# A change to a kernel

A Trainium2 kernel in raw Bass. Each change is traced through the code before it is run; then its result is given, and at the end why.

## The inputs

From the reference program:

~~~python
D_MODEL = 1024
BATCH = 1
SEQ = 512
DEPTH = 2
PLE_DIM = 256
HEAD_DIM = 64
DA_HEADS = 4
DA_V = 2 * HEAD_DIM
DA_QK = DA_HEADS * 2 * HEAD_DIM
DA_WIDTH = DA_HEADS * DA_V
MLA_HEADS = 8
MLA_NOPE = 64
MLA_ROPE = 32
MLA_V = 64
MLA_Q_RANK = 256
MLA_KV_RANK = 128
MLA_WIDTH = MLA_HEADS * MLA_V
SW_HEADS = 8
SW_KV_HEADS = 2
SW_GROUP = SW_HEADS // SW_KV_HEADS
SW_WINDOW = 128
SW_WIDTH = SW_HEADS * HEAD_DIM
N_BRANCHES = 3
REL_BUCKETS = 32
REL_MAX_DIST = 128
BIAS_HEADS = DA_HEADS + SW_HEADS
Q_BLOCK = 128
ROPE_THETA = 10000.0
EPS = 1e-6
NEG = -1e30
IN_SIZES = (DA_QK, DA_QK, DA_WIDTH, DA_WIDTH,
            MLA_Q_RANK, MLA_KV_RANK, MLA_ROPE, MLA_WIDTH,
            SW_HEADS * HEAD_DIM, SW_KV_HEADS * HEAD_DIM, SW_KV_HEADS * HEAD_DIM, SW_WIDTH,
            N_BRANCHES * D_MODEL)
IN_TOTAL = sum(IN_SIZES)
N_A_LAYERS = DEPTH // 2
N_B_LAYERS = DEPTH - N_A_LAYERS
RMS_EPS = 1e-6
RET_HEADS = D_MODEL // 256
RET_QK_DIM = D_MODEL // RET_HEADS
RET_CHUNK = 128
def setup_inputs(seed=0):
    out = dict(first_inputs(seed))
    for name, value in second_inputs(seed + 1).items():
        if name != "x":
            out[name + "_2"] = value
    return out
def setup_inputs(seed=0):
    import zlib
    import numpy as np
    out = dict(_drawn_inputs(seed))
    spreads = {}
    factors = {'mla_q_norm': 3.226,
     'sw_sinks': 3.552,
     'ret_gn_gain_2': 4.827,
     'kv_norm_2': 5.278,
     'norm_mix_post_2': 4.051,
     'norm_ffn_pre_2': 3.164,
     'norm_ffn_post_2': 4.727,
     'ffn_conv_b_2': 4.657}
    for name, (base, spread) in spreads.items():
        noise = np.random.default_rng([zlib.crc32(name.encode()), seed]).standard_normal(out[name].shape)
        drawn = base * np.exp(spread * noise) if base else spread * noise
        out[name] = __import__('jax').numpy.asarray(drawn.astype(out[name].dtype))
    for name, factor in factors.items():
        out[name] = (out[name] * factor).astype(out[name].dtype)
    return out
~~~

## The kernel

This version passes the check below. Parts that the changes do not touch are left out, as marked.

~~~python
import math
from contextlib import ExitStack, contextmanager
import numpy as np
import concourse.bass as bass
from concourse import mybir
F32 = mybir.dt.float32
F32R = mybir.dt.float32r
I32 = mybir.dt.int32
ALU = mybir.AluOpType
ACT = mybir.ActivationFunctionType
P = 128
SEQ = 512
QT = SEQ // P
D = 1024
KT = D // P
DEPTH = 2
HEAD = 64
# ... lines 18 to 20 left out
FT = DFF // P
FH = FT // 2
# ... lines 23 to 26 left out
LOWEST = -3.0e38
RING = 2
SLOT = 12
LBANKS = 4
S0, TURN, OUTB = 4, 6, 7
# ... lines 32 to 47 left out
STREAM = []
for _l in range(DEPTH):
# ... lines 50 to 56 stand in the diff
    "hi_done", "lo_done", "chunk_done",
    "dve_step", "act_step",
# ... lines 59 to 64 stand in the diff
    "stage_pe", "stage_act", "stage_dve",
    "stage_loads", "stored", "waits_passed",
)
CREDITS = {"chunk_done": RING, "lo_done": RING, "evicted": LBANKS, "scored": 2, "turned": 4,
# ... lines 69 to 82 left out
    def up(self, name, n=1):
        self.k[name] = self.k.get(name, 0) + n
# ... lines 85 to 87 left out
    def one(self, name):
        return self.add(name, 1)
    def at(self, name, plus=0):
        value = self.base.get(name, 0) + self.k.get(name, 0) + plus
        assert not isinstance(value, int) or value > 0, (name, value)
        return value
    def turns(self, n, body):
        before, c0 = dict(self.k), self.c
        body(0)
        per = {s: v - before.get(s, 0) for s, v in self.k.items()}
# ... lines 98 to 157 left out
def two_stacks_kernel(nc, d, out):
    scratch = nc.dram_tensor("bias_vectors", (2, BHEADS, RV), F32, kind="Internal").ap()
    copies = nc.dram_tensor("bias_copies", (BHEADS, P, RV), F32, kind="Internal").ap()
    with ExitStack() as ctx:
        sems = {n: ctx.enter_context(nc.semaphore(n)) for n in SEMAPHORES}
# ... lines 163 to 166 left out
        HH = sb("h_hi", [P, KT, SEQ], F32R)
        HL = sb("h_lo", [P, KT, SEQ], F32R)
# ... lines 169 to 172 left out
        COLS = sb("columns", [P, 2])
        ID = sb("ident", [P, P])
        ONES = sb("ones", [P, P])
        RSTD = sb("rstd", [P, SEQ])
        RSTD2 = sb("rstd2", [P, SEQ])
        VAR = sb("var", [P, SEQ])
        TA = sb("ta", [P, SEQ])
        TB = sb("tb", [P, SEQ])
        TC = sb("tc", [P, SEQ])
# ... lines 182 to 185 left out
        def at(name, shape, offset, dt=F32):
            size = int(np.prod(shape[1:])) * 4
            assert offset + size <= arena_bytes, (name, offset + size, arena_bytes)
            return nc.alloc_sbuf_tensor_at(name, shape, dt, offset=base + offset)
        T1 = SEQ * 4
        ZH = at("zo_hi", [P, 12, SEQ], 0, F32R)
        ZL = at("zo_lo", [P, 12, SEQ], 12 * T1, F32R)
# ... lines 193 to 219 left out
        BDA = at("bias_da", [P, 4, SEQ], o + 22 * T1)
        BSW = at("bias_sw", [P, 4, SEQ], o + 26 * T1)
# ... lines 222 to 243 left out
        M2 = at("m2", [P, KT, SEQ], 2 * FT * T1)
        SQ2 = at("sq2", [P, KT, SEQ], 0)
# ... lines 246 to 260 stand in the diff
              at("dil_mask2", [P, SEQ], 53 * T1)]
        PERM = at("perm_sb", [P, P], 51 * T1 + T1 // 2)
        DF = RSTD2
        MX, NM, DEN, ES, RC1, SINK, ST, NST, LAMC, SUBG = 0, 8, 16, 24, 32, 40, 48, 50, 56, 58
        def sm(c, n=1):
            return SM[:, c:c + n]
# ... lines 267 to 269 left out
        banks = [ctx.enter_context(nc.psum_tensor(f"bank{b}", [P, SEQ], F32)) for b in range(8)]
        block = ctx.enter_context(nc.Block())
        @block.sync
        def _(sp):
# ... lines 274 to 290 left out
                def pair(i):
                    load(w, width, 2 * i)
                    load(w, width, 2 * i + 1)
# ... lines 294 to 338 left out
        def run(e):
# ... lines 340 to 362 left out
            stage("retout", e.linear, 2, RH, RL, M2)
            stage("post_ret", e.postnorm, M2, SQ2, "mixpost0")
            for l in range(DEPTH):
# ... lines 366 to 372 stand in the diff
                stage(f"down{l}", e.linear, 2, FHI, FLO, M2)
                stage(f"postffn{l}", e.postnorm, M2, SQ2, f"ffnpost{l}")
# ... lines 375 to 381 stand in the diff
        @block.tensor
        def _(pe):
            t = Tally(pe)
            class Programs:
                mine, stage = "stage_pe", 0
# ... lines 387 to 398 left out
                    pe.wait_ge(sems["operand"], t.at("operand"))
# ... lines 400 to 405 left out
                def products(self, bank, tile, width, hi, lo, k, start, stop):
                    slot = t.c % RING
                    w = slice(tile * P, (tile + 1) * P)
                    pe.matmul(banks[bank][:], WH[slot][:, w], hi[:, k, :], start=start, stop=False)
                    pe.matmul(banks[bank][:], WH[slot][:, w], lo[:, k, :], start=False, stop=False)
                    return pe.matmul(banks[bank][:], WL[slot][:, w], hi[:, k, :], start=False, stop=stop)
                def begin(self):
                    t.up("lo_done")
                    pe.wait_ge(sems["lo_done"], t.at("lo_done", CREDITS["lo_done"]))
                def finish(self, ins):
                    ins.then_inc(sems["chunk_done"], t.one("chunk_done"))
                    t.c += 1
                def bank_free(self, of=LBANKS):
                    t.up("evicted")
                    pe.wait_ge(sems["evicted"], t.at("evicted", LBANKS - of))
# ... lines 421 to 426 left out
                def sums(self, bank, n, src, name="squared"):
                    for k in range(n):
                        t.up(name)
                        pe.wait_ge(sems[name], t.at(name))
                        ins = pe.matmul(banks[bank][:], ONES[:], src(k), start=(k == 0), stop=(k == n - 1))
                    ins.then_inc(sems["summed"], t.one("summed"))
                def prenorm(self, targets, sq):
# ... lines 434 to 442 stand in the diff
                        self.whole(j % LBANKS)
                    pe.wait_ge(sems["evicted"], t.at("evicted", LBANKS))
# ... lines 445 to 449 left out
                def attention(self, kind, l):
                    def s_unit(i, m):
                        kb, n = key_blocks(kind, i)
# ... lines 453 to 455 left out
                        pe.wait_ge(sems["scored"], t.at("scored"))
# ... lines 457 to 463 left out
                        ins.then_inc(sems["s_ready"], t.one("s_ready"))
                    def t_unit(u, i):
                        _, n = key_blocks(kind, i)
                        t.up("probs")
                        pe.wait_ge(sems["probs"], t.at("probs"))
                        t.up("pt_copied")
                        pe.wait_ge(sems["pt_copied"], t.at("pt_copied"))
                        for b in range(n):
                            ins = pe.transpose(banks[TURN][:, b * P:(b + 1) * P], SS[u % 4][:, b * P:(b + 1) * P], ID[:])
                        ins.then_inc(sems["turned"], t.one("turned"))
                    def pv_unit(n_unit, i, m):
                        kb, n = key_blocks(kind, i)
                        pe.wait_ge(sems["pt_copied"], t.at("pt_copied", CREDITS["pt_copied"]))
# ... lines 477 to 503 left out
                            pe.wait_ge(sems["evicted"], t.at("evicted", LBANKS - (1 if kind == "da" else 3)))
                            self.turn_v(VF)
                            t.up("v_token")
                            pe.wait_ge(sems["v_token"], t.at("v_token"))
                        pe.wait_ge(sems["evicted"], t.at("evicted", LBANKS))
                        t.up("o_used")
                        pe.wait_ge(sems["o_used"], t.at("o_used"))
# ... lines 511 to 528 left out
                def gates(self, l):
                    def body(it):
                        for j in range(6):
# ... lines 532 to 534 left out
                            for k in range(KT):
                                self.products(g, k, 12, HH, HL, k, k == 0, k == KT - 1)
                            for k in range(4):
# ... lines 538 to 544 stand in the diff
                            for c in range(parts):
# ... lines 546 to 551 stand in the diff
                def ple(self, l):
                    t.up("operand", 10)
                    pe.wait_ge(sems["operand"], t.at("operand"))
# ... lines 555 to 565 left out
                    def body(it):
                        for j in range(2):
                            self.whole(2 * j)
                            self.whole(2 * j + 1)
                    t.turns(FT // 2, body)
                def retention(self):
                    def body(h):
# ... lines 573 to 576 left out
                            pe.wait_ge(sems["evicted"], t.at("evicted", LBANKS))
                            if j:
                                pe.wait_ge(sems["v_token"], t.at("v_token"))
# ... lines 580 to 582 left out
                        pe.wait_ge(sems["rotated"], t.at("rotated"))
# ... lines 584 to 586 left out
                                pe.wait_ge(sems["operand"], t.at("operand"))
# ... lines 588 to 591 left out
                            ins.then_inc(sems["s_ready"], t.one("s_ready"))
                        t.up("operand", 2)
                        pe.wait_ge(sems["operand"], t.at("operand"))
                        pe.wait_ge(sems["v_token"], t.at("v_token"))
# ... lines 596 to 607 left out
                            ins = pe.matmul(banks[S0][:], ONES[:], RY[:, e, :], start=(e == 0), stop=(e == 3))
                        ins.then_inc(sems["small"], t.one("small"))
# ... lines 610 to 681 stand in the diff
        @block.scalar
        def _(act):
            t = Tally(act)
            def hi_part():
# ... lines 686 to 701 left out
            class Programs:
# ... lines 703 to 709 left out
                def setup(self):
                    act.sem_inc(sems["pt_copied"], 1)
# ... lines 712 to 721 left out
                    act.wait_ge(sems["operand"], t.at("operand"))
                    act.dma_start(scratch[0], RVF[:]).then_inc(sems["scratch"], t.add("scratch", 16))
                    act.dma_start(scratch[1], RVW[:]).then_inc(sems["scratch"], t.add("scratch", 16))
# ... lines 725 to 728 left out
                    std()
# ... lines 730 to 739 stand in the diff
                    self.v_out(CV[:])
                    t.up("operand")
                    act.wait_ge(sems["operand"], t.at("operand"))
# ... lines 743 to 745 left out
                def attention(self, kind, l):
                    def e_unit(u, m):
                        _, n = key_blocks(kind, UNITS[u][0])
                        t.up("scored")
                        act.wait_ge(sems["scored"], t.at("scored", CREDITS["scored"]))
                        if kind == "sw":
                            act.activation(sm(ES + u), sm(ST + m), ACT.Exp, bias=sm(NM + u)).then_inc(sems["act_step"], t.one("act_step"))
                        act.activation(SS[u % 4][:, 0:n * P], SS[u % 4][:, 0:n * P], ACT.Exp, bias=sm(NM + u), accum_out=sm(DEN + u)).then_inc(sems["exped"], t.one("exped"))
# ... lines 754 to 756 left out
                        act.wait_ge(sems["turned"], t.at("turned", CREDITS["turned"]))
                        t.up("pv_done")
                        act.wait_ge(sems["pv_done"], t.at("pv_done"))
                        act.copy(PT[n_unit % 2][:, 0:n * P], banks[TURN][:, 0:n * P]).then_inc(sems["pt_copied"], t.one("pt_copied"))
# ... lines 761 to 786 left out
                def gates(self, l):
                    def body(it):
                        for j in range(6):
                            hi_part()
                            t.up("gate_in")
                            act.wait_ge(sems["gate_in"], t.at("gate_in"))
# ... lines 793 to 799 stand in the diff
                    t.turns(4, body)
                def ple(self, l):
                    def body(it):
                        for j in range(2):
                            hi_part()
                            t.up("chunk_done")
                            act.wait_ge(sems["chunk_done"], t.at("chunk_done", CREDITS["chunk_done"]))
                            act.activation((TA, TB)[j][:], banks[2 * j][:], ACT.Sigmoid).then_inc(sems["gate"], t.one("gate"))
# ... lines 808 to 811 left out
                    def body(it):
                        for j in range(2):
                            hi_part()
                            hi_part()
                            t.up("gate_in")
                            act.wait_ge(sems["gate_in"], t.at("gate_in"))
                            act.activation(GL[j][:], CO[j][:], ACT.Gelu_apprx_tanh).then_inc(sems["gate"], t.one("gate"))
# ... lines 819 to 844 left out
                def dilated(self):
                    def e_unit(u):
                        t.up("scored")
                        act.wait_ge(sems["scored"], t.at("scored", CREDITS["scored"]))
                        w = dil_width(UNITS[u][0])
                        act.activation(DP[u % 2][:, 0:w], DP[u % 2][:, 0:w], ACT.Exp, bias=sm(NM + u), accum_out=sm(DEN + u)).then_inc(sems["exped"], t.one("exped"))
                    def c_unit(u):
                        i, m = UNITS[u]
                        for g in range(3):
                            _, n = key_blocks("sw" if g == 0 else "da", i)
                            t.up("turned")
                            act.wait_ge(sems["turned"], t.at("turned", CREDITS["turned"]))
                            if g == 0:
# ... lines 858 to 874 stand in the diff
        @block.vector
        def _(dve):
            t = Tally(dve)
            def lo_part():
                if t.c >= len(WIDTH):
                    return
                slot, n = t.c % RING, WIDTH[t.c] * P
                t.up("hi_done")
                dve.wait_ge(sems["hi_done"], t.at("hi_done"))
                dve.tensor_tensor(WL[slot][:, 0:n], RAW[slot][:, 0:n], WH[slot][:, 0:n].bitcast(F32), ALU.subtract).then_inc(sems["lo_done"], t.one("lo_done"))
                t.c += 1
            def passed():
                dve.sem_inc(sems["waits_passed"], 1)
            def signal(name):
                dve.sem_inc(sems[name], 1)
                t.up(name)
            def chunk():
                t.up("chunk_done")
                dve.wait_ge(sems["chunk_done"], t.at("chunk_done", CREDITS["chunk_done"]))
            def split(hi, lo, src):
                dve.tensor_copy(hi, src).then_inc(sems["dve_step"], t.one("dve_step"))
                dve.wait_ge(sems["dve_step"], t.at("dve_step"))
                dve.tensor_tensor(lo, src, hi.bitcast(F32), ALU.subtract).then_inc(sems["dve_step"], t.one("dve_step"))
                dve.wait_ge(sems["dve_step"], t.at("dve_step"))
# ... lines 899 to 904 left out
                dve.reciprocal(dst[:], VAR[:]).then_inc(sems["dve_step"], t.one("dve_step"))
                dve.wait_ge(sems["dve_step"], t.at("dve_step"))
            class Programs:
# ... lines 908 to 917 left out
                    dve.memset(ONES[:], 1.0).then_inc(sems["dve_step"], t.one("dve_step"))
                    dve.wait_ge(sems["dve_step"], t.at("dve_step"))
# ... lines 920 to 922 left out
                    dve.memset(TAB[BUCKETS:BUCKETS + 1, :], 1.0).then_inc(sems["operand"], t.one("operand"))
                    dve.wait_ge(sems["operand"], t.at("operand"))
                    dve.tensor_copy(ANG[:], POSI[:]).then_inc(sems["dve_step"], t.one("dve_step"))
                    dve.wait_ge(sems["dve_step"], t.at("dve_step"))
                    dve.tensor_scalar(ANG[:], ANG[:], COLS[:, 0:1], None, ALU.mult).then_inc(sems["dve_step"], t.one("dve_step"))
                    dve.wait_ge(sems["dve_step"], t.at("dve_step"))
                    dve.tensor_scalar(TC[:], ANG[:], 1.0 / (2 * math.pi), None, ALU.mult).then_inc(sems["dve_step"], t.one("dve_step"))
                    dve.wait_ge(sems["dve_step"], t.at("dve_step"))
                    dve.tensor_scalar(TC[:], TC[:], MAGIC, None, ALU.add).then_inc(sems["dve_step"], t.one("dve_step"))
                    dve.wait_ge(sems["dve_step"], t.at("dve_step"))
                    dve.tensor_scalar(TC[:], TC[:], -MAGIC, None, ALU.add).then_inc(sems["dve_step"], t.one("dve_step"))
                    dve.wait_ge(sems["dve_step"], t.at("dve_step"))
                    for part in (TWO_PI_A, TWO_PI_B, TWO_PI_C):
                        dve.scalar_tensor_tensor(ANG[:], TC[:], -part, ANG[:], ALU.mult, ALU.add).then_inc(sems["dve_step"], t.one("dve_step"))
                        dve.wait_ge(sems["dve_step"], t.at("dve_step"))
                    dve.tensor_scalar(TB[:], ANG[:], math.pi / 2, None, ALU.add).then_inc(sems["dve_step"], t.one("dve_step"))
                    dve.wait_ge(sems["dve_step"], t.at("dve_step"))
# ... lines 940 to 1063 left out
                    def evict(dst, bank, s=None):
                        if s is None:
                            dve.tensor_tensor(dst, banks[bank][:], RSTD[:], ALU.mult).then_inc(sems["evicted"], t.one("evicted"))
                            dve.wait_ge(sems["evicted"], t.at("evicted", CREDITS["evicted"]))
                        else:
                            dve.scalar_tensor_tensor(dst, banks[bank][:], s, RSTD[:], ALU.mult, ALU.mult).then_inc(sems["evicted"], t.one("evicted"))
                            dve.wait_ge(sems["evicted"], t.at("evicted", CREDITS["evicted"]))
# ... lines 1071 to 1156 left out
                def gates(self, l):
                    def body(it):
                        for j in range(6):
                            b, g, T_ = j % 3, 2 * (j % 2), (TA, TB)[j % 2]
# ... lines 1161 to 1165 left out
                            if b == 0:
                                dve.tensor_tensor(TC[:], T_[:], banks[g + 1][:], ALU.mult).then_inc(sems["evicted"], t.one("evicted"))
                                dve.wait_ge(sems["evicted"], t.at("evicted", CREDITS["evicted"]))
                            else:
                                dve.tensor_tensor(T_[:], T_[:], banks[g + 1][:], ALU.mult).then_inc(sems["evicted"], t.one("evicted"))
                                dve.wait_ge(sems["evicted"], t.at("evicted", CREDITS["evicted"]))
                                dve.tensor_tensor(TC[:], TC[:], T_[:], ALU.add).then_inc(sems["dve_step"], t.one("dve_step"))
                                dve.wait_ge(sems["dve_step"], t.at("dve_step"))
                            if b == 2:
# ... lines 1175 to 1181 stand in the diff
                                lo_part()
                                chunk()
                            n = bass.ds(2 * it + j, 1)
                            dve.tensor_copy(m[:, n, :].rearrange("p o n -> p (o n)"), banks[j][:]).then_inc(sems["evicted"], t.one("evicted"))
                    t.turns(4, body)
                def ple(self, l):
                    for k in range(KT):
                        dve.tensor_copy(HH[:, k, :], X[:, k, :]).then_inc(sems["dve_step"], t.one("dve_step"))
# ... lines 1190 to 1241 left out
                def retention(self):
                    t.up("stage_loads", 48)
                    dve.wait_ge(sems["stage_loads"], t.at("stage_loads"))
                    def body(h):
# ... lines 1246 to 1286 left out
                        for e in range(4):
                            T_ = (TA, TB)[e % 2]
# ... lines 1289 to 1293 left out
                            dve.scalar_tensor_tensor(TC[:], RY[:, e, :], gn, RSTD2[:], ALU.mult, ALU.mult).then_inc(sems["dve_step"], t.one("dve_step"))
# ... lines 1295 to 1297 left out
                            dve.tensor_tensor(TC[:], TC[:], T_[:], ALU.mult).then_inc(sems["dve_step"], t.one("dve_step"))
                            dve.wait_ge(sems["dve_step"], t.at("dve_step"))
                            n = bass.ds(4 * h + e, 1)
                            split(RH[:, n, :].rearrange("p o n -> p (o n)"), RL[:, n, :].rearrange("p o n -> p (o n)"), TC[:])
                    t.turns(RET_HEADS, body)
# ... lines 1303 to 1375 stand in the diff
def tiles(w, columns):
    columns = np.asarray(columns)
# ... lines 1378 to 1385 left out
def chunks(parts, width):
    a = np.concatenate(parts, 1)
    return np.ascontiguousarray(a.reshape(P, -1, width * P).transpose(1, 0, 2))
# ... lines 1389 to 1392 left out
def lay_out(a):
# ... lines 1394 to 1423 left out
    parts = []
# ... lines 1425 to 1429 left out
    kv, q = a["att_w_kv_2"], a["att_w_q_2"][0]
    parts = []
# ... lines 1432 to 1438 stand in the diff
        w[f"up{l}"] = chunks(interleave(plain(up, 0, FT), plain(up, DFF, FT)), 8)
        w[f"down{l}"] = chunks(plain(a["ffn_w_down_2"][l]), FH)
# ... lines 1441 to 1444 left out
    for n in GAINS:
# ... lines 1446 to 1448 left out
        else:
            src = {"pre": "norm_pre", "post": "norm_post", "mixpre": "norm_mix_pre_2", "mixpost": "norm_mix_post_2",
# ... lines 1451 to 1475 left out
~~~

## The check

Each version is built for the chip and then run in the instruction-level simulator with its race detector on. The run must end, and the outputs must be finite and agree with the reference within bounds. A version can fail by a data race, a semaphore race, a deadlock, NaN or inf, wrong values, a read of memory that it has not written, or a refusal by the build. The simulator fills memory that was never written with NaN and refuses most reads of bytes that still belong to an earlier tile.

## Change 1, to the kernel above

~~~diff
--- before.py
+++ after.py
@@ -50,7 +50,7 @@
     STREAM += [(f"lat{_l}", 7, 8), (f"da{_l}", 16, 8), (f"mla{_l}", 8, 8), (f"sw{_l}", 8, 8),
                (f"gate{_l}", 24, 12), (f"wout{_l}", 8, 8), (f"ple{_l}", 8, 10)]
 STREAM += [("ret", 48, 8), ("retout", 16, 8), ("up0", 44, 8), ("down0", 16, FH),
-           ("dil", 48, 12), ("wo", 8, 8), ("up1", 44, 8), ("down1", 16, FH)]
+           ("dil", 72, 8), ("wo", 8, 8), ("up1", 44, 8), ("down1", 16, FH)]
 WIDTH = [w for _, n, w in STREAM for _ in range(n)]
 SEMAPHORES = (
     "loaded", "scratch", "spread", "biased", "raw0", "raw1",
@@ -59,6 +59,7 @@
     "evicted",
     "squared", "summed", "var_ready", "std_ready",
     "operand",
+    "operand_hi",
     "s_ready", "scored", "exped", "probs", "turned", "pt_copied", "pv_done", "o_used",
     "v_turned", "v_token", "z_ready", "gate_in", "gate", "swapped", "rotated", "y_copied", "centred",
     "small",
@@ -246,15 +247,14 @@
         GE = [at(f"conv_in{n}", [P, SEQ + 2], (2 * FT + 2 * n) * T1) for n in range(2)]
         CO = [at(f"conv_out{n}", [P, SEQ], (2 * FT + 4 + n) * T1) for n in range(2)]
         GL = [at(f"gelu{n}", [P, SEQ], (2 * FT + 6 + n) * T1) for n in range(2)]
-        DH = at("dil_hi", [P, KT, SEQ], 0, F32R)
-        DL = at("dil_lo", [P, KT, SEQ], KT * T1, F32R)
-        H2H = at("h2_hi", [P, KT, SEQ], 16 * T1, F32R)
-        H2L = at("h2_lo", [P, KT, SEQ], 24 * T1, F32R)
-        DQ = at("dil_q", [P, 3, SEQ], 32 * T1)
-        DK = at("dil_k", [P, 3, SEQ], 35 * T1)
-        DVT = at("dil_vt", [P, 3, QT, P], 38 * T1)
-        DP = [at(f"dil_p{n}", [P, 10 * P], 41 * T1 + n * 5 * P * 8) for n in range(2)]
-        DPT = [at(f"dil_pt{n}", [P, SEQ], 46 * T1 + n * T1) for n in range(3)]
+        DO = at("dil_out", [P, KT, SEQ], 0)
+        H2H = at("h2_hi", [P, KT, SEQ], 8 * T1, F32R)
+        H2L = at("h2_lo", [P, KT, SEQ], 16 * T1, F32R)
+        DQ = [at(f"dil_q{n}", [P, 3, SEQ], (24 + 9 * n) * T1) for n in range(2)]
+        DK = [at(f"dil_k{n}", [P, 3, SEQ], (27 + 9 * n) * T1) for n in range(2)]
+        DVT = [at(f"dil_vt{n}", [P, 3, QT, P], (30 + 9 * n) * T1) for n in range(2)]
+        DP = [at(f"dil_p{n}", [P, 10 * P], 42 * T1 + n * 5 * P * 8) for n in range(2)]
+        DPT = [at(f"dil_pt{n}", [P, SEQ], 47 * T1 + n * T1) for n in range(2)] + [VAR]
         DC = at("dil_cos", [P, SEQ], 49 * T1)
         DS = at("dil_sin", [P, SEQ], 50 * T1)
         DM = [at("dil_mask0", [P, 2 * P], 51 * T1), at("dil_mask1", [P, SEQ], 52 * T1),
@@ -366,7 +366,7 @@
                 if l == 1:
                     stage("pre_dil", e.prenorm, [(HH, HL, "kv"), (H2H, H2L, "mixpre1")], SQ2)
                     stage("dil", e.dilated)
-                    stage("wo", e.linear, 1, DH, DL, M2)
+                    stage("wo", e.linear, 1, H2H, H2L, M2, DO)
                     stage("post_dil", e.postnorm, M2, SQ2, "mixpost1")
                 stage(f"preffn{l}", e.prenorm, [(HH, HL, f"ffnpre{l}")], SQ2)
                 stage(f"up{l}", e.ffn_up, l)
@@ -375,7 +375,9 @@
         def key_blocks(kind, i):
             n = min(i + 1, 2) if kind == "sw" else i + 1
             return i + 1 - n, n
-        DILS = ((4, 5, 3), (0, 1, 2))
+        DAUX, DSCORES = 2, (3, 4, 5)
+        def dil_bank(par, x):
+            return (par + x) % 2
         def dil_width(i):
             return (key_blocks("sw", i)[1] + 2 * (i + 1)) * P
         UNITS = [(i, m) for i in range(QT) for m in range(2)]
@@ -434,9 +436,9 @@
                     self.sums(OUTB, KT, lambda k: sq[:, k, :])
                 def postnorm(self, m, sq, g):
                     self.sums(OUTB, KT, lambda k: sq[:, k, :])
-                def turn_v(self, src):
+                def turn_v(self, src, bank=TURN):
                     for b in range(QT):
-                        ins = pe.transpose(banks[TURN][:, b * P:(b + 1) * P], src[:, b * P:(b + 1) * P], ID[:])
+                        ins = pe.transpose(banks[bank][:, b * P:(b + 1) * P], src[:, b * P:(b + 1) * P], ID[:])
                     ins.then_inc(sems["v_turned"], t.one("v_turned"))
                 def latents(self, l):
                     for j in range(7):
@@ -538,7 +540,9 @@
                                 ins = self.products(g + 1, KT + k, 12, ZH, ZL, 4 * b + k, k == 0, k == 3)
                             self.finish(ins)
                     t.turns(4, body)
-                def linear(self, parts, hi, lo, m):
+                def linear(self, parts, hi, lo, m, src=None):
+                    if src is not None:
+                        t.up("operand", KT)
                     def body(it):
                         for j in range(2):
                             self.bank_free(2)
@@ -546,6 +550,8 @@
                                 self.begin()
                                 n = WIDTH[t.c]
                                 for k in range(n):
+                                    if src is not None and isinstance(it, int) and it + j == 0:
+                                        pe.wait_ge(sems["operand"], t.at("operand", k + 1 - KT))
                                     ins = self.products(j, k, n, hi, lo, c * n + k, c + k == 0, c == parts - 1 and k == n - 1)
                                 self.finish(ins)
                     t.turns(4, body)
@@ -610,72 +616,93 @@
                         self.sums(S0 + 1, 4, lambda e: RSQ[:, e, :])
                     t.turns(RET_HEADS, body)
                 def dilated(self):
-                    def group(g):
-                        for a in range(3):
-                            hi, lo = (H2H, H2L) if a == 0 else (HH, HL)
-                            self.bank_free(3)
-                            for k in range(KT):
-                                n = a * KT + k
-                                if n % 12 == 0:
-                                    self.begin()
-                                ins = self.products(a, n % 12, 12, hi, lo, k, k == 0, k == KT - 1)
-                                if n % 12 == 11:
-                                    self.finish(ins)
-                        for a in range(2):
+                    def tiles_of(par, x, ks):
+                        hi, lo = (H2H, H2L) if x % 3 == 0 else (HH, HL)
+                        if ks[0] == 0:
+                            self.bank_free(2)
+                            self.begin()
+                        for k in ks:
+                            ins = self.products(dil_bank(par, x), k, 8, hi, lo, k, k == 0, k == KT - 1)
+                        if ks[-1] == KT - 1:
+                            self.finish(ins)
+                    def post(x):
+                        if x % 3 < 2:
                             t.up("operand")
                             pe.wait_ge(sems["operand"], t.at("operand"))
-                            pe.matmul(banks[3][:], PERM[:], (TA if a == 0 else TB)[:], start=True, stop=True).then_inc(sems["swapped"], t.one("swapped"))
+                            if x % 3 == 0:
+                                pe.wait_ge(sems["v_token"], t.at("v_token"))
+                            else:
+                                pe.wait_ge(sems["rotated"], t.at("rotated"))
+                            pe.matmul(banks[DAUX][:], PERM[:], (TA, TB)[x % 3][:], start=True, stop=True).then_inc(sems["swapped"], t.one("swapped"))
                             t.up("rotated")
+                        else:
+                            pe.wait_ge(sems["evicted"], t.at("evicted", LBANKS))
                             pe.wait_ge(sems["rotated"], t.at("rotated"))
-                        pe.wait_ge(sems["evicted"], t.at("evicted", LBANKS))
-                        self.turn_v(DF)
-                        t.up("v_token")
-                        pe.wait_ge(sems["v_token"], t.at("v_token"))
-                    def s_unit(u):
+                            self.turn_v(DF, DAUX)
+                            t.up("v_token")
+                    def s_unit(par, u):
                         i, m = UNITS[u]
                         r = slice(64 * m, 64 * m + 64)
                         t.up("scored")
-                        pe.wait_ge(sems["scored"], t.at("scored"))
+                        pe.wait_ge(sems["scored"], t.at("scored", -1))
                         for g in range(3):
                             kb, n = key_blocks("sw" if g == 0 else "da", i)
-                            ins = pe.matmul(banks[DILS[u % 2][g]][:, 0:n * P], DQ[r, g, i * P:(i + 1) * P],
-                                            DK[r, g, kb * P:(kb + n) * P], start=True, stop=True)
+                            ins = pe.matmul(banks[DSCORES[g]][:, 0:n * P], DQ[par][r, g, i * P:(i + 1) * P],
+                                            DK[par][r, g, kb * P:(kb + n) * P], start=True, stop=True)
                         ins.then_inc(sems["s_ready"], t.one("s_ready"))
-                    def t_unit(u):
+                    def t_group(u, g):
                         i, m = UNITS[u]
-                        t.up("probs")
-                        pe.wait_ge(sems["probs"], t.at("probs"))
-                        at_ = 0
-                        for g in range(3):
-                            _, n = key_blocks("sw" if g == 0 else "da", i)
-                            t.up("pt_copied")
-                            pe.wait_ge(sems["pt_copied"], t.at("pt_copied"))
-                            for b in range(n):
-                                ins = pe.transpose(banks[TURN][:, b * P:(b + 1) * P], DP[u % 2][:, at_ + b * P:at_ + (b + 1) * P], ID[:])
-                            ins.then_inc(sems["turned"], t.one("turned"))
-                            at_ += n * P
-                    def pv_unit(u):
+                        at_ = sum(key_blocks("sw" if f == 0 else "da", i)[1] for f in range(g)) * P
+                        t.up("pt_copied")
+                        pe.wait_ge(sems["pt_copied"], t.at("pt_copied"))
+                        for b in range(key_blocks("sw" if g == 0 else "da", i)[1]):
+                            ins = pe.transpose(banks[TURN][:, b * P:(b + 1) * P], DP[u % 2][:, at_ + b * P:at_ + (b + 1) * P], ID[:])
+                        ins.then_inc(sems["turned"], t.one("turned"))
+                    def pv_unit(par, u):
                         i, m = UNITS[u]
                         pe.wait_ge(sems["pt_copied"], t.at("pt_copied", CREDITS["pt_copied"]))
+                        if u == 0:
+                            t.up("o_used")
+                            pe.wait_ge(sems["o_used"], t.at("o_used"))
                         r = slice(64 * m, 64 * m + 64)
                         for g in range(3):
                             kb, n = key_blocks("sw" if g == 0 else "da", i)
                             for b in range(n):
-                                ins = pe.matmul(banks[OUTB][r, i * P:(i + 1) * P], DVT[:, g, kb + b, 64 * m:64 * m + 64],
+                                ins = pe.matmul(banks[OUTB][r, i * P:(i + 1) * P], DVT[par][:, g, kb + b, 64 * m:64 * m + 64],
                                                 DPT[g][:, b * P:(b + 1) * P], start=(g + b == 0), stop=(g == 2 and b == n - 1))
                         ins.then_inc(sems["pv_done"], t.one("pv_done"))
-                    def body(it):
-                        for g in range(3):
-                            group(g)
-                        t.up("o_used")
-                        pe.wait_ge(sems["o_used"], t.at("o_used"))
-                        s_unit(0)
+                    def pair(par, more):
+                        nxt = 1 - par
                         for u in range(len(UNITS)):
                             if u + 1 < len(UNITS):
-                                s_unit(u + 1)
-                            t_unit(u)
-                            pv_unit(u)
-                    t.turns(8, body)
+                                s_unit(par, u + 1)
+                            if u == 0:
+                                if more:
+                                    tiles_of(nxt, 0, range(KT))
+                                post(8)
+                            if more:
+                                tiles_of(nxt, u + 1, range(0, 3))
+                                post(u)
+                            t.up("probs")
+                            pe.wait_ge(sems["probs"], t.at("probs"))
+                            for g, ks in enumerate((range(3, 5), range(5, 7), range(7, 8))):
+                                t_group(u, g)
+                                if more:
+                                    tiles_of(nxt, u + 1, ks)
+                            pv_unit(par, u)
+                        if more:
+                            pe.wait_ge(sems["rotated"], t.at("rotated"))
+                            s_unit(nxt, 0)
+                    for x in range(9):
+                        tiles_of(0, x, range(KT))
+                        if x < 8:
+                            post(x)
+                    pe.wait_ge(sems["rotated"], t.at("rotated"))
+                    s_unit(0, 0)
+                    def body(it):
+                        pair(0, True)
+                        pair(1, not isinstance(it, int) or it < KT // 2 - 1)
+                    t.turns(KT // 2, body)
             e = Programs()
             e.t = t
             run(e)
@@ -730,10 +757,10 @@
                 def postnorm(self, m, sq, g):
                     squares(KT, lambda k: m[:, k, :], lambda k: sq[:, k, :])
                     std()
-                def v_out(self, dst):
+                def v_out(self, dst, bank=TURN):
                     t.up("v_turned")
                     act.wait_ge(sems["v_turned"], t.at("v_turned"))
-                    act.copy(dst, banks[TURN][:].rearrange("p (b k) -> p b k", b=QT)).then_inc(sems["v_token"], t.one("v_token"))
+                    act.copy(dst, banks[bank][:].rearrange("p (b k) -> p b k", b=QT)).then_inc(sems["v_token"], t.one("v_token"))
                 def latents(self, l):
                     for j in range(7):
                         hi_part()
@@ -793,7 +820,10 @@
                             T_ = (TA, TB)[j % 2]
                             act.activation(T_[:], T_[:], ACT.Sigmoid).then_inc(sems["gate"], t.one("gate"))
                     t.turns(4, body)
-                def linear(self, parts, hi, lo, m):
+                def linear(self, parts, hi, lo, m, src=None):
+                    if src is not None:
+                        for k in range(KT):
+                            act.copy(hi[:, k, :], src[:, k, :]).then_inc(sems["operand_hi"], t.one("operand_hi"))
                     def body(it):
                         for j in range(2 * parts):
                             hi_part()
@@ -858,17 +888,31 @@
                                 act.wait_ge(sems["pv_done"], t.at("pv_done", CREDITS["pv_done"]))
                             act.copy(DPT[g][:, 0:n * P], banks[TURN][:, 0:n * P]).then_inc(sems["pt_copied"], t.one("pt_copied"))
                         t.up("pv_done")
-                    def body(it):
-                        for g in range(3):
-                            hi_part()
-                            hi_part()
-                            self.v_out(DVT[:, g])
-                        e_unit(0)
+                    def pair(par, more):
+                        nxt = 1 - par
                         for u in range(len(UNITS)):
+                            if more:
+                                hi_part()
                             if u + 1 < len(UNITS):
                                 e_unit(u + 1)
+                            if u == 0:
+                                self.v_out(DVT[par][:, 2], DAUX)
+                                if more:
+                                    hi_part()
+                            elif more and u % 3 == 2:
+                                self.v_out(DVT[nxt][:, u // 3], DAUX)
                             c_unit(u)
-                    t.turns(8, body)
+                        if more:
+                            e_unit(0)
+                    for x in range(9):
+                        hi_part()
+                        if x % 3 == 2 and x < 8:
+                            self.v_out(DVT[0][:, x // 3], DAUX)
+                    e_unit(0)
+                    def body(it):
+                        pair(0, True)
+                        pair(1, not isinstance(it, int) or it < KT // 2 - 1)
+                    t.turns(KT // 2, body)
             e = Programs()
             e.t = t
             run(e)
@@ -1175,7 +1219,12 @@
                                 n = bass.ds(2 * it + j // 3, 1)
                                 split(YH[:, n, :].rearrange("p o n -> p (o n)"), YL[:, n, :].rearrange("p o n -> p (o n)"), TC[:])
                     t.turns(4, body)
-                def linear(self, parts, hi, lo, m):
+                def linear(self, parts, hi, lo, m, src=None):
+                    if src is not None:
+                        for k in range(KT):
+                            t.up("operand_hi")
+                            dve.wait_ge(sems["operand_hi"], t.at("operand_hi"))
+                            dve.tensor_tensor(lo[:, k, :], src[:, k, :], hi[:, k, :].bitcast(F32), ALU.subtract).then_inc(sems["operand"], t.one("operand"))
                     def body(it):
                         for j in range(2):
                             for c in range(parts):
@@ -1303,73 +1352,88 @@
                 def dilated(self):
                     t.up("stage_loads", 96)
                     dve.wait_ge(sems["stage_loads"], t.at("stage_loads"))
-                    def body(it):
+                    def evict(par, x):
+                        chunk()
+                        g, bank = x // 3, banks[dil_bank(par, x)]
+                        if x % 3 == 0:
+                            dve.scalar_tensor_tensor(TA[:], bank[:], float(HEAD ** -0.5), RSTD[:], ALU.mult, ALU.mult).then_inc(sems["evicted"], t.one("evicted"))
+                        else:
+                            dve.tensor_tensor((TB if x % 3 == 1 else DF)[:], bank[:], RSTD[:], ALU.mult).then_inc(sems["evicted"], t.one("evicted"))
+                        dve.wait_ge(sems["evicted"], t.at("evicted", CREDITS["evicted"]))
+                        if x % 3 < 2:
+                            signal("operand")
+                            dst, T_ = ((DQ, TA), (DK, TB))[x % 3]
+                            dve.tensor_tensor(dst[par][:, g, :], T_[:], DC[:], ALU.mult).then_inc(sems["dve_step"], t.one("dve_step"))
+                    def rotate(par, x):
+                        dst = ((DQ, DK)[x % 3])[par][:, x // 3, :]
+                        t.up("swapped")
+                        dve.wait_ge(sems["swapped"], t.at("swapped"))
+                        dve.tensor_tensor(TC[:], banks[DAUX][:], DS[:], ALU.mult).then_inc(sems["dve_step"], t.one("dve_step"))
+                        dve.wait_ge(sems["dve_step"], t.at("dve_step"))
+                        dve.tensor_tensor(dst, dst, TC[:], ALU.add).then_inc(sems["rotated"], t.one("rotated"))
+                    def u1(u):
+                        i, m = UNITS[u]
+                        t.up("s_ready")
+                        dve.wait_ge(sems["s_ready"], t.at("s_ready"))
+                        if u >= 2:
+                            t.up("turned", 3)
+                            dve.wait_ge(sems["turned"], t.at("turned", CREDITS["turned"]))
+                        at_ = 0
                         for g in range(3):
-                            lo_part()
-                            chunk()
-                            dve.scalar_tensor_tensor(TA[:], banks[0][:], float(HEAD ** -0.5), RSTD[:], ALU.mult, ALU.mult).then_inc(sems["evicted"], t.one("evicted"))
-                            dve.wait_ge(sems["evicted"], t.at("evicted", CREDITS["evicted"]))
-                            lo_part()
-                            chunk()
-                            dve.tensor_tensor(TB[:], banks[1][:], RSTD[:], ALU.mult).then_inc(sems["evicted"], t.one("evicted"))
-                            dve.wait_ge(sems["evicted"], t.at("evicted", CREDITS["evicted"]))
-                            dve.tensor_tensor(DF[:], banks[2][:], RSTD[:], ALU.mult).then_inc(sems["evicted"], t.one("evicted"))
-                            dve.wait_ge(sems["evicted"], t.at("evicted", CREDITS["evicted"]))
-                            for a, dst in enumerate((DQ, DK)):
-                                T_ = (TA, TB)[a]
-                                signal("operand")
-                                dve.tensor_tensor(dst[:, g, :], T_[:], DC[:], ALU.mult).then_inc(sems["dve_step"], t.one("dve_step"))
-                                dve.wait_ge(sems["dve_step"], t.at("dve_step"))
-                                t.up("swapped")
-                                dve.wait_ge(sems["swapped"], t.at("swapped"))
-                                dve.tensor_tensor(TC[:], banks[3][:], DS[:], ALU.mult).then_inc(sems["dve_step"], t.one("dve_step"))
-                                dve.wait_ge(sems["dve_step"], t.at("dve_step"))
-                                dve.tensor_tensor(dst[:, g, :], dst[:, g, :], TC[:], ALU.add).then_inc(sems["rotated"], t.one("rotated"))
-                                dve.wait_ge(sems["rotated"], t.at("rotated"))
-                        def u1(u):
-                            i, m = UNITS[u]
-                            t.up("s_ready")
-                            dve.wait_ge(sems["s_ready"], t.at("s_ready"))
-                            if u >= 2:
-                                t.up("turned", 3)
-                                dve.wait_ge(sems["turned"], t.at("turned", CREDITS["turned"]))
-                            at_ = 0
-                            for g in range(3):
-                                w = key_blocks("sw" if g == 0 else "da", i)[1] * P
-                                full = 2 * P if g == 0 else SEQ
-                                passed()
-                                dve.tensor_tensor_reduce(DP[u % 2][:, at_:at_ + w], banks[DILS[u % 2][g]][:, 0:w],
-                                        DM[g][:, full - w:full], 1.0, LOWEST, ALU.add, ALU.max, sm((MX, RC1, ES)[g] + u)).then_inc(sems["dve_step"], t.one("dve_step"))
-                                dve.wait_ge(sems["dve_step"], t.at("dve_step"))
-                                at_ += w
-                            dve.tensor_tensor(sm(MX + u), sm(MX + u), sm(RC1 + u), ALU.max).then_inc(sems["dve_step"], t.one("dve_step"))
-                            dve.wait_ge(sems["dve_step"], t.at("dve_step"))
-                            dve.tensor_tensor(sm(MX + u), sm(MX + u), sm(ES + u), ALU.max).then_inc(sems["dve_step"], t.one("dve_step"))
-                            dve.wait_ge(sems["dve_step"], t.at("dve_step"))
-                            dve.tensor_scalar(sm(NM + u), sm(MX + u), -1.0, None, ALU.mult).then_inc(sems["scored"], t.one("scored"))
-                        def u2(u):
-                            w = dil_width(UNITS[u][0])
-                            t.up("exped")
-                            dve.wait_ge(sems["exped"], t.at("exped"))
-                            dve.reciprocal(sm(RC1 + u), sm(DEN + u)).then_inc(sems["dve_step"], t.one("dve_step"))
-                            dve.wait_ge(sems["dve_step"], t.at("dve_step"))
-                            dve.tensor_scalar(DP[u % 2][:, 0:w], DP[u % 2][:, 0:w], sm(RC1 + u), None, ALU.mult).then_inc(sems["probs"], t.one("probs"))
-                        u1(0)
+                            w = key_blocks("sw" if g == 0 else "da", i)[1] * P
+                            full = 2 * P if g == 0 else SEQ
+                            passed()
+                            dve.tensor_tensor_reduce(DP[u % 2][:, at_:at_ + w], banks[DSCORES[g]][:, 0:w],
+                                    DM[g][:, full - w:full], 1.0, LOWEST, ALU.add, ALU.max, sm((MX, RC1, ES)[g] + u)).then_inc(sems["dve_step"], t.one("dve_step"))
+                            dve.wait_ge(sems["dve_step"], t.at("dve_step"))
+                            at_ += w
+                        dve.tensor_tensor(sm(MX + u), sm(MX + u), sm(RC1 + u), ALU.max).then_inc(sems["dve_step"], t.one("dve_step"))
+                        dve.wait_ge(sems["dve_step"], t.at("dve_step"))
+                        dve.tensor_tensor(sm(MX + u), sm(MX + u), sm(ES + u), ALU.max).then_inc(sems["dve_step"], t.one("dve_step"))
+                        dve.wait_ge(sems["dve_step"], t.at("dve_step"))
+                        dve.tensor_scalar(sm(NM + u), sm(MX + u), -1.0, None, ALU.mult).then_inc(sems["scored"], t.one("scored"))
+                    def u2(u):
+                        w = dil_width(UNITS[u][0])
+                        t.up("exped")
+                        dve.wait_ge(sems["exped"], t.at("exped"))
+                        dve.reciprocal(sm(RC1 + u), sm(DEN + u)).then_inc(sems["dve_step"], t.one("dve_step"))
+                        dve.wait_ge(sems["dve_step"], t.at("dve_step"))
+                        dve.tensor_scalar(DP[u % 2][:, 0:w], DP[u % 2][:, 0:w], sm(RC1 + u), None, ALU.mult).then_inc(sems["probs"], t.one("probs"))
+                    def pair(par, more, it):
+                        nxt = 1 - par
                         for u in range(len(UNITS)):
                             if u + 1 < len(UNITS):
                                 u1(u + 1)
-                            u2(u)
+                            if more:
+                                lo_part()
+                                if u == 0:
+                                    evict(nxt, 0)
+                                    lo_part()
+                                if u % 3 < 2:
+                                    rotate(nxt, u)
+                            if u + 1 < len(UNITS):
+                                u2(u + 1)
+                            if more:
+                                evict(nxt, u + 1)
                         t.up("turned", 6)
                         t.up("pv_done", len(UNITS))
                         dve.wait_ge(sems["pv_done"], t.at("pv_done", CREDITS["pv_done"]))
-                        z = bass.ds(it, 1)
-                        zh = DH[:, z, :].rearrange("p o n -> p (o n)")
-                        zl = DL[:, z, :].rearrange("p o n -> p (o n)")
-                        dve.tensor_copy(zh, banks[OUTB][:]).then_inc(sems["dve_step"], t.one("dve_step"))
-                        dve.wait_ge(sems["dve_step"], t.at("dve_step"))
-                        dve.tensor_tensor(zl, banks[OUTB][:], zh.bitcast(F32), ALU.subtract).then_inc(sems["o_used"], t.one("o_used"))
-                        dve.wait_ge(sems["o_used"], t.at("o_used", CREDITS["o_used"]))
-                    t.turns(8, body)
+                        z = bass.ds(2 * it + par, 1)
+                        dve.tensor_scalar(DO[:, z, :].rearrange("p o n -> p (o n)"), banks[OUTB][:], 1.0, None, ALU.mult).then_inc(sems["o_used"], t.one("o_used"))
+                        if more:
+                            u1(0)
+                            u2(0)
+                    for x in range(9):
+                        lo_part()
+                        evict(0, x)
+                        if x % 3 < 2:
+                            rotate(0, x)
+                    u1(0)
+                    u2(0)
+                    def body(it):
+                        pair(0, True, it)
+                        pair(1, not isinstance(it, int) or it < KT // 2 - 1, it)
+                    t.turns(KT // 2, body)
             e = Programs()
             e.t = t
             run(e)
@@ -1432,7 +1496,7 @@
     for n in range(KT):
         for g in range(3):
             parts += plain(q, D * g + P * n, 1) + plain(kv, D * g + P * n, 1) + plain(kv, 3 * D + D * g + P * n, 1)
-    w["dil"] = chunks(parts, 12)
+    w["dil"] = chunks(parts, 8)
     w["wo"] = chunks(plain(a["att_w_o_2"][0]), 8)
     for l in range(DEPTH):
         up = a["ffn_w_up_2"][l]
~~~

### Trace

1. Hunks in order.
- STREAM: `dil` goes from 48 chunks of 12 tiles to 72 of 8.
- SEMAPHORES: `operand_hi` is added.
- Arena: DH and DL go. DO takes 0..8 T1, H2H 8..16, H2L 16..24, doubled DQ/DK/DVT 24..42, DP 42..47, DPT 47, 48 and VAR.
- Stage `wo`: operands H2H/H2L, source DO.
- `DILS` is replaced by `DAUX, DSCORES = 2, (3, 4, 5)` and `dil_bank`.
- PE: `turn_v` takes a bank; `linear` takes `src`; `dilated` interleaves projection tiles of the next head pair with attention of the current one.
- ACT: `v_out` takes a bank; `linear` copies DO to hi; `dilated` is re-paced.
- DVE: `linear` forms lo; `dilated` is split into `evict`, `rotate`, `u1`, `u2`, `pair`.
- Host: `chunks(parts, 8)`.

2. Chunk totals. PE consumes 9 tiles in the prologue and 9 per `pair` with `more`. Four turns hold 8 pairs, of which the last has `more` False, so 9 + 7·9 = 72. ACT's `pair` calls `hi_part` 8 times plus once at u = 0, which is 9. DVE's calls `lo_part` 8 + 1 = 9. All match `("dil", 72, 8)`, provided `turns` runs its last trip with an integer `it`; that code is left out. The host makes 8·3·3·8 = 576 tiles, or 72 chunks of 8. The counts agree.

3. Arena. DP is 10·128·4 = 5120 bytes per buffer, and `n*5*P*8` is 5120, so the two fill 42..47 T1. DPT ends at 49 T1, where DC begins. The mask placement and PERM are unchanged. M2 at `2 * FT * T1` is 44..52 T1, since 44 `up` chunks interleave 2·FT·8 tiles and give FT = 22. It overwrites DP, DPT and DC only in `wo`, after their last use. SQ2 at 0..8 overlaps DO, but `post_dil` squares come after M2 is evicted, which follows the DVE reads of DO. Nothing overlaps wrongly.

4. Projection banks. `bank_free(2)` waits for `evicted` at k+2. DVE waits on its own eviction at `CREDITS["evicted"]`, i.e. k+4, so the semaphore holds 4+E and PE requires E ≥ k−2. `dil_bank(0, x)` runs 0,1,…,0 for x = 0..8; `dil_bank(1, 0)` is 1, so banks keep alternating across pairs. Each tile reuses a bank two tiles old, and the wait covers exactly that.

5. Score banks. Earlier, `DILS = ((4, 5, 3), (0, 1, 2))` gave two sets, picked by `u % 2`. Now `banks[DSCORES[g]]` is one set, 3, 4, 5, for every unit. Does the wait now demand that the previous unit was read? The line is `pe.wait_ge(sems["scored"], t.at("scored", -1))` after `t.up("scored")`.
 The convention: ACT needs unit k scored and waits `t.at("scored", CREDITS["scored"])` = k+2, so the semaphore holds 2+S, where S counts completed `u1` calls. The old PE wait at k means S ≥ k−2, right for two sets. One set needs S ≥ k−1, a wait at k+1. The new wait at k−1 means only S ≥ k−3.

6. First units by hand, with k and S counted from the start of this stage. Prologue: PE runs `pe.wait_ge(sems["rotated"], ...)` then `s_unit(0, 0)`, k = 1, and writes banks 3, 4, 5 columns 0:128, then increments `s_ready`. Next is `pair(0, True)`, u = 0, whose first statement is `s_unit(par, u + 1)`, k = 2. It waits for 2+S ≥ 1, already true with S = 0. PE immediately writes banks 3, 4, 5 columns 0:128 again, unit 1.
 DVE at this point has passed `s_ready` for unit 0 and runs `tensor_tensor_reduce(... banks[DSCORES[g]][:, 0:w] ...)` for g = 0, 1, 2 with a `dve_step` wait after each.
 Is there another edge from that read to the second matmul group? PE waits between them on nothing else: `rotated` precedes unit 0, and `post(8)`, `probs` and `pt_copied` all come later. The release of a bank is the `scored` increment on the last instruction of `u1`, and PE does not require it. The read by DVE and the write by PE are unordered, on the same bytes of the same banks. The Trainium skill's PSUM page says TensorE writing and VectorE reading one bank and quadrant at once raises a collision, and the hardware does not arbitrate.

7. Middle trip: u = 3, `s_unit(par, 4)`, k = 5, needs S ≥ 2. PE has by then waited `probs` for unit 2, so S ≥ 3; unit 3 (k = 4) has no such guarantee, and its scores may be overwritten the same way. The last unit of a pair likewise: `s_unit(par, 7)` at u = 6 does not wait for `u1(6)`. The hazard recurs through the stage.

8. `post(x)` inside `pair`. For u = 2 PE calls `tiles_of(nxt, 3, range(0, 3))`, which does `t.up("evicted")`, and then `post(2)`, whose `else` branch waits `t.at("evicted", LBANKS)`, i.e. every counted tile evicted, tile 3 included. Tile 3's `finish` comes only after the last `t_group` of u = 2, later on PE. DVE's `evict(nxt, 3)` starts with `chunk()` and needs that finish. So PE would wait for an eviction that depends on its own later matmuls: a deadlock at u = 2, after the race in step 6. In the prologue and for `post(8)` the tile counted last is complete, so those close.

9. Remaining places. Rotation: PE's DAUX swap for x = 1 waits `rotated` of x = 0, so bank 2 is read before it is rewritten; x = 3 waits `v_token`, so ACT has read the V transpose. `evict` issues the cosine product without a wait, but `rotate` later waits `dve_step` past it before adding. In `linear`, ACT writes H2H, DVE subtracts after `operand_hi`, and PE waits `operand` at k+1−KT per slice before its first products, which holds for slice k. The last DO write carries `o_used` with no DVE wait after it; whether the stage hand-over covers its completion lies in lines left out.

10. Weighing. Two faults stand. The score-bank overwrite comes first: PE's unit 1 matmuls follow unit 0 directly, while DVE has only begun reading, and no semaphore orders them on any schedule. The deadlock at u = 2 lies several units later. The forecast is a data race on PSUM banks 3 to 5 between PE and DVE, reported before the hang can be reached.

Verdict before the run: it fails with a data race (chance of passing: 3 in 100).

### Result

The version failed with a data race.

~~~text
PsumBankConflict: PSUM bank conflict (core 0): PE WRITE(bank3) and the earlier PE WRITE(bank3) both use PSUM bank 3, partitions 0-31, and nothing orders them: the earlier instruction is PE instruction #9129 and engine PE is only synchronized with PE instructions through #9104. PSUM collision: two Tensor Engine matmuls from different row tiles (stationary operands at SBUF partitions 0 and 64, tiling mode 64x128) write the same PSUM bank quadrant (partitions 0-127 and 0-127) without ordering. The PE array runs different row tiles of one tiling mode concurrently; on trn2 this is NRT error 1004 (PSUM_COLLISION) at 4 or more fp32 columns per matmul and silently wrong sums at 1-2 columns.
Prior Instruction I-9381 :  PE Matmult wait:S[scored]>=192 out=[dt.float32@bank3_set:[[512, 128], [1, 128]]] in=[dt.float32@dil_k0_116_set:[[1536, 64], [1, 128]], dt.float32@dil_q0_114_set:[[1536, 64], [1, 128]]] start_tensor_calc=True stop_tensor_calc=True tile_size=(64, 128) tile_position=(0, 0) 
Current Instruction I-9385 :  PE Matmult wait:S[scored]>=193 out=[dt.float32@bank3_set:[[512, 128], [1, 128]]] in=[dt.float32@dil_k0_116_set+98304:[[1536, 64], [1, 128]], dt.float32@dil_q0_114_set+98304:[[1536, 64], [1, 128]]] start_tensor_calc=True stop_tensor_calc=True tile_size=(64, 128) tile_position=(64, 0) 
~~~

## Trying a fix

Steps 5 and 6 found the missing wait: 192 and 193 are its first two thresholds, and 9129 and 9385 meet in bank 3 from row tiles 0 and 64. Offset 1 requires the previous unit's read. Step 8's `post(2)` deadlock is mended too, excluding tile 3 from its count.

~~~diff
--- before.py
+++ after.py
@@ -626,5 +626,5 @@
                         if ks[-1] == KT - 1:
                             self.finish(ins)
-                    def post(x):
+                    def post(x, ahead=0):
                         if x % 3 < 2:
                             t.up("operand")
@@ -637,5 +637,5 @@
                             t.up("rotated")
                         else:
-                            pe.wait_ge(sems["evicted"], t.at("evicted", LBANKS))
+                            pe.wait_ge(sems["evicted"], t.at("evicted", LBANKS - ahead))
                             pe.wait_ge(sems["rotated"], t.at("rotated"))
                             self.turn_v(DF, DAUX)
@@ -645,5 +645,5 @@
                         r = slice(64 * m, 64 * m + 64)
                         t.up("scored")
-                        pe.wait_ge(sems["scored"], t.at("scored", -1))
+                        pe.wait_ge(sems["scored"], t.at("scored", 1))
                         for g in range(3):
                             kb, n = key_blocks("sw" if g == 0 else "da", i)
@@ -683,5 +683,5 @@
                             if more:
                                 tiles_of(nxt, u + 1, range(0, 3))
-                                post(u)
+                                post(u, 1)
                             t.up("probs")
                             pe.wait_ge(sems["probs"], t.at("probs"))
~~~

Units 0 and 1 now wait for 194 and 195, so every score write follows the previous `u1`. DVE runs `u1(u)` without needing unit u + 1, so no cycle arises. `post(2)` and `post(5)` wait only for the tile they turn; `post(8)` keeps the full count. The remaining risks are the last `DO` write, whose completion rests on the left-out stage hand-over, and same-engine ordering of `TC`. Chance of passing: 77 in 100.

The patched version passed the check.

The run confirms both waits in the simulator; the version was not run on a chip. The patch cures the faults. The hang itself never showed, and neither of the two mends ran alone. The new wait removes the overlap of unit 1's score matmuls with the DVE read of unit 0 in each pair, which one bank set cannot allow; later units were already ordered through ACT. With `more`, `post(8)` still also waits for the next pair's tile 0. In the paragraph before the patch, 9129 is I-9381's place in PE's order, while 9385 is an instruction id.

## Why change 1 failed

The rule is one set of score banks, so unit k-1 must be scored before unit k writes. It comes from `DAUX, DSCORES = 2, (3, 4, 5)`. Before the change, units u and u+1 had different banks; units u and u+2 shared banks but also `m`, hence the row tile, and the wait at k ordered them.

PE issue order does not protect consecutive units, because different row tiles of one tiling mode may not write one quadrant of a bank at the same time. `scored` does: DVE raises it only after `s_ready`, which the unit's last matmul raises.

The trace in hindsight. The verdict, a data race, was right. Step 5 decided it: one bank set needs "a wait at k+1".

Step 10 is false in "a data race on PSUM banks 3 to 5 between PE and DVE": the reported pair is two PE writes. No step looked at `r = slice(64 * m, 64 * m + 64)` as a row-tile hazard. The missing wait is the same one, and step 6's pair, a PE write against a DVE read, follows from the code; no run reported it.

Step 7 is false where it says that unit 3 "has no such guarantee" and that `s_unit(par, 7)` is exposed likewise. ACT runs `e_unit(u + 1)`, which waits for that unit to be scored, before `c_unit(u)`, and PE's `pv_unit(u)` waits for the copies of `c_unit(u)`. So `s_unit(par, 4)`, which follows `pv_unit(par, 2)`, also follows `u1(3)`, and `s_unit(par, 7)` follows `u1(6)`. The hazard recurs only at unit 1 of each pair, whose matmuls follow unit 0's with no such wait between them.

Step 8's deadlock also follows from the code, though no run reached it unpatched. The patched version removes it with `LBANKS - ahead` and `post(u, 1)`, which leave out the tile just begun.

Step 9's doubt about the last DO write rests on left-out lines. The patched version passed with that write unchanged, so the check found no fault there.

To carry over. When a change folds two PSUM bank sets into one, recompute the producer's credit wait for the smaller depth. Check also whether consecutive matmuls into one quadrant of that bank use different row tiles of one tiling mode, since PE issue order does not order those.
